# A change to a kernel

A Trainium2 kernel in Tile for eight cores. Each change is traced through the code before it is run; then its result is given, and at the end why.

## The inputs

From the reference program:

~~~python
D_MODEL = 1024
BATCH = 1
SEQ = 512
DEPTH = 2
N_META = 16
N_MIXERS = 2
EXPAND = 2
D_INNER = EXPAND * D_MODEL
RMS_EPS = 1e-6
N_RWKV_LAYERS = (DEPTH + 1) // 2
N_MLA_LAYERS = DEPTH // 2
RWKV_HEAD = 64
RWKV_HEADS = D_INNER // RWKV_HEAD
DECAY_LORA = 64
AAA_LORA = 64
RWKV_WIDTHS = (D_INNER, D_INNER, D_INNER, D_INNER, DECAY_LORA, AAA_LORA)
N_LERP = len(RWKV_WIDTHS)
RWKV_IN = sum(RWKV_WIDTHS)
GN_EPS = 64e-5
MLA_HEADS = 16
QK_NOPE = 128
QK_ROPE = 64
V_HEAD = 128
Q_LORA = 512
KV_LORA = 256
MLA_IN = Q_LORA + KV_LORA + QK_ROPE + D_INNER
ROPE_THETA = 10000.0
Q_BLOCK = 128
kernel_name = "hybrid_rwkv7_mla_meta_sandwich"
_drawn_inputs = setup_float32
def setup_float32(seed: int = 0) -> dict:
    key = jax.random.key(0)
    ks = jax.random.split(key, 24)
    f32 = jnp.float32
    nrm = lambda k, shape, s: jax.random.normal(k, shape, f32) * s
    NR, NM = N_RWKV_LAYERS, N_MLA_LAYERS
    return {
        "x": nrm(ks[0], (BATCH, SEQ, D_MODEL), 1.0),
        "meta_tokens": nrm(ks[1], (N_META, D_MODEL), 1.0),
        "norm_pre": 1.0 + nrm(ks[2], (DEPTH, D_MODEL), 0.02),
        "norm_post": 1.0 + nrm(ks[3], (DEPTH, D_MODEL), 0.02),
        "rwkv_mu": jax.random.uniform(ks[4], (NR, N_LERP, D_MODEL), f32),
        "rwkv_w_in": nrm(ks[5], (NR, D_MODEL, RWKV_IN), D_MODEL ** -0.5),
        "rwkv_w0": -2.0 + nrm(ks[6], (NR, D_INNER), 0.5),
        "rwkv_w2": nrm(ks[7], (NR, DECAY_LORA, D_INNER), 0.5 * DECAY_LORA ** -0.5),
        "rwkv_a0": nrm(ks[8], (NR, D_INNER), 0.1),
        "rwkv_a2": nrm(ks[9], (NR, AAA_LORA, D_INNER), 0.5 * AAA_LORA ** -0.5),
        "rwkv_k_k": 0.85 + nrm(ks[10], (NR, D_INNER), 0.05),
        "rwkv_k_a": 1.0 + nrm(ks[11], (NR, D_INNER), 0.05),
        "rwkv_r_k": nrm(ks[12], (NR, D_INNER), 0.1),
        "rwkv_ln_w": 1.0 + nrm(ks[13], (NR, D_INNER), 0.02),
        "rwkv_ln_b": nrm(ks[14], (NR, D_INNER), 0.02),
        "rwkv_w_out": nrm(ks[15], (NR, D_INNER, D_MODEL), D_INNER ** -0.5),
        "mla_w_in": nrm(ks[16], (NM, D_MODEL, MLA_IN), D_MODEL ** -0.5),
        "mla_q_norm": 1.0 + nrm(ks[17], (NM, Q_LORA), 0.02),
        "mla_w_q_up": nrm(ks[18], (NM, Q_LORA, MLA_HEADS * (QK_NOPE + QK_ROPE)), Q_LORA ** -0.5),
        "mla_kv_norm": 1.0 + nrm(ks[19], (NM, KV_LORA), 0.02),
        "mla_w_kv_up": nrm(ks[20], (NM, KV_LORA, MLA_HEADS * (QK_NOPE + V_HEAD)), KV_LORA ** -0.5),
        "mla_w_out": nrm(ks[21], (NM, D_INNER, D_MODEL), D_INNER ** -0.5),
    }
def setup_float32(seed=0):
    import zlib
    import numpy as np
    out = dict(_drawn_inputs(seed))
    spreads = {}
    factors = {'rwkv_k_k': 3.247,
     'rwkv_ln_w': 2.969,
     'mla_q_norm': 5.321,
     'mla_kv_norm': 3.479,
     'rwkv_ln_b': 3.634}
    for name, (base, spread) in spreads.items():
        noise = np.random.default_rng([zlib.crc32(name.encode()), seed]).standard_normal(out[name].shape)
        drawn = base * np.exp(spread * noise) if base else spread * noise
        out[name] = __import__('jax').numpy.asarray(drawn.astype(out[name].dtype))
    for name, factor in factors.items():
        out[name] = (out[name] * factor).astype(out[name].dtype)
    return out
def setup_inputs():
    return {k: jnp.asarray(v).astype(jnp.bfloat16) for k, v in setup_float32(0).items()}
~~~

## The kernel

This version passes the check below. Parts that the changes do not touch are left out, as marked.

~~~python
import math
import numpy as np
import ml_dtypes
import concourse.bass as bass
import concourse.tile as tile
from concourse import mybir
F = mybir.dt.float32
B = mybir.dt.bfloat16
U16 = mybir.dt.uint16
A = mybir.AluOpType
# ... lines 11 to 17 stand in the diff
        "rwkv_w0": (None, S8),
        "rwkv_w2": (None, None, S8),
        "rwkv_a0": (None, S8),
        "rwkv_a2": (None, None, S8),
        "rwkv_k_k": (None, S8),
        "rwkv_k_a": (None, S8),
        "rwkv_r_k": (None, S8),
        "rwkv_ln_w": (None, S8),
# ... lines 26 to 29 left out
def _consts():
    cols = {}
    parts = []
    off = 0
    def add(name, a):
        nonlocal off
        cols[name] = (off, a.shape[1])
# ... lines 37 to 53 left out
    add("cen", np.eye(128) - bd / 64.0)
    add("i64", np.eye(128)[:, :64] + np.eye(128)[:, 64:])
    ncol1 = off
    add("cmask", np.where(i[:, None] >= i[None, :], 0.0, -1e30))
    half = 32
    inv = np.exp(-math.log(10000.0) * np.arange(half, dtype=np.float32) / half)
    pos = np.arange(16, 528, dtype=np.float32)
    ang = pos[None, :] * inv[:, None]
# ... lines 62 to 74 stand in the diff
    cols, ncol1, big, pk = _consts()
    cdram = nc.inline_tensor(big, name="kconst")
    pkdram = nc.inline_tensor(pk, name="kropek")
    pid = nc.partition_id()
    from contextlib import ExitStack
    es = ExitStack()
    cp = es.enter_context(tc.sbuf_pool(name="cp", bufs=1))
    NC_ = big.shape[1]
    cst = cp.tile([128, NC_], B, name="cst")
    def C(name, lo=0, hi=None):
        o, w = cols[name]
        return cst[:, o + lo:o + (w if hi is None else hi)]
# ... lines 87 to 106 stand in the diff
    SY.dma_start(out=wl[:], in_=win[:, :, 8192:8320])
    wa2 = pp_.tile([128, 2, 256], B, name="wa2")
# ... lines 109 to 125 stand in the diff
    V.memset(epsc[:], 1e-6)
    dummy = cp.tile([128, 1], F, name="dummy")
    krz = cp.tile([128, 2, 528], B, name="krz")
    mwin = ins["mla_w_in"][0].rearrange("(k p) n -> p k n", p=128)
    wqu = ins["mla_w_q_up"][0].rearrange("(k p) (h c) -> p k h c", p=128, h=2)
    wq = cp.tile([128, 4, 2, 128], B, name="wq")
    wqr = cp.tile([128, 4, 2, 64], B, name="wqr")
    wqs = cp.tile([128, 4, 2, 64], B, name="wqs")
    for h in range(2):
        SY.dma_start(out=wq[:, :, h, :], in_=wqu[:, :, h, 0:128])
        SY.dma_start(out=wqr[:, :, h, :], in_=wqu[:, :, h, 128:192])
    wkv = cp.tile([128, 2, 2, 256], B, name="wkv")
    SY.dma_start(out=wkv[:], in_=ins["mla_w_kv_up"][0].rearrange("(k p) (h c) -> p k h c", p=128, h=2))
    pc = cp.tile([128, 116], F, name="pc")
    yt = cp.tile([128, 8, 2, 66], B, name="yt")
    with ExitStack() as p1:
        sp = p1.enter_context(tc.sbuf_pool(name="sp", bufs=1))
        ps = p1.enter_context(tc.psum_pool(name="ps", bufs=1))
        def pt(tag, bufs, shape=(128, 512), dt=F):
            return ps.tile(list(shape), dt, tag=tag, bufs=bufs, name=tag)
        pp = pt("pj", 2, (128, 128), B)
        PE.transpose(pp[:, 0:128], prow[:], ident)
        V.tensor_copy(out=pc[:, 14:78], in_=pp[:, 0:64])
        def late_params():
            pp = pt("pj", 2, (128, 128), B)
            PE.transpose(pp[:, 0:128], prob[:], ident)
            V.tensor_copy(out=pc[:, 0:14], in_=pp[:, 0:14])
            V.tensor_copy(out=pc[:, 78:84], in_=pp[:, 16:22])
            V.tensor_scalar(out=pc[:, 100:116], in0=pp[:, 22:38], scalar1=0.5, scalar2=None, op0=A.mult)
            V.tensor_scalar(out=pc[:, 84:88], in0=pc[:, 0:4], scalar1=0.5, scalar2=None, op0=A.mult)
            V.tensor_scalar(out=pc[:, 88:90], in0=pc[:, 6:8], scalar1=0.5, scalar2=None, op0=A.mult)
            V.tensor_scalar(out=pc[:, 90:92], in0=pc[:, 6:8], scalar1=-0.5, scalar2=1.0, op0=A.mult, op1=A.add)
            for m in range(2):
                V.tensor_scalar(out=rkb[:, m, :], in0=C("bd"), scalar1=pc[:, 8 + m:9 + m], scalar2=None, op0=A.mult)
# ... lines 160 to 295 stand in the diff
            kr = ht("kr", [128, 2, 272], F)
            sq = ht("sq", [128, 2, 272])
            kp = ht("kp", [128, 2, 272], F)
            for m in range(2):
# ... lines 300 to 306 stand in the diff
                yield
            lnk = ht("lnk", [128, 2, 272], F)
            for m in range(2):
                p2 = pt("pj", 2)
                PE.matmul(p2[:, 0:NT], C("bd"), sq[:, m, 0:NT], start=True, stop=True)
                V.tensor_scalar(out=lnk[:, m, 0:NT], in0=p2[:, 0:NT], scalar1=1e-24, scalar2=None, op0=A.max)
# ... lines 313 to 325 stand in the diff
                        V.tensor_tensor_scan(out=cc[si][:, m, c, 1:n + 1], data0=ones[:, 0:n], data1=thw[:, m, o + c * n:o + (c + 1) * n], initial=0.0, op0=A.add, op1=A.add)
                mid = n // 2
                V.tensor_tensor(out=ce[si][:], in0=cc[si][:], in1=cc[si][:, :, :, mid:mid + 1].to_broadcast([128, 2, nch, n + 1]), op=A.subtract)
                SC.activation(out=Ep[si][:, :, :, 1:n + 2], in_=ce[si][:], func=AF.Exp, scale=-K0)
                SC.activation(out=En[si][:], in_=ce[si][:, :, :, 1:n + 1], func=AF.Exp, scale=K0)
# ... lines 331 to 340 stand in the diff
            Kt = [ht(f"Kt_{n}", [128, 2, nch, n], bufs=2) for si, (o, nch, n) in enumerate(segs)]
            for si, (o, nch, n) in enumerate(segs):
                def sg(t):
                    return t[:, :, o:o + nch * n].rearrange("p m (c n) -> p m c n", n=n)
                V.scalar_tensor_tensor(out=AR[si][:, :, :, 0, :], in0=sg(kr), scalar=-1.0, in1=Ep[si][:, :, :, 1:n + 1], op0=A.mult, op1=A.mult)
                V.tensor_tensor(out=Kt[si][:], in0=sg(kp), in1=En[si][:], op=A.mult)
                PO.tensor_tensor(out=Bt[si][:], in0=sg(bv_), in1=En[si][:], op=A.mult)
# ... lines 348 to 354 stand in the diff
                yield
            vb = ht("vb", [128, 2, 272], bufs=2)
# ... lines 357 to 366 stand in the diff
                V.tensor_tensor(out=bo[:, m, 0:NT], in0=p2[:, 0:NT], in1=vb[:, m, 0:NT], op=A.mult)
                yield
# ... lines 369 to 386 stand in the diff
            yield
        CH = [(0, 0, 0, 16, 0), (0, 1, 0, 128, 16), (0, 1, 1, 128, 144), (1, 0, 0, 128, 0), (1, 0, 1, 128, 128)]
        K = {}
        def chunk_gen(ci):
# ... lines 391 to 407 stand in the diff
                r0, r1 = 64 * q, 64 * q + 64
                p3 = pt("ch", 4, (128, 2, 2, 32))
                for m in range(2):
                    for b in blk:
                        PE.matmul(p3[b, 0, m, 0:bw], AR[r0:r1, m, c, 0, b], Bt[r0:r1, m, c, b], start=True, stop=True)
                        PE.matmul(p3[b, 1, m, 0:bw], Bt[r0:r1, m, c, b], AR[r0:r1, m, c, 0, b], start=True, stop=True)
                p1 = pt("ch", 4, (128, 2, 2, 128))
# ... lines 415 to 419 left out
            for q in range(2):
                r0, r1 = 64 * q, 64 * q + 64
# ... lines 422 to 445 left out
            def akv():
                pa = pt("ch", 4, (128, 4, 64))
                for q in range(2):
                    for m in range(2):
                        PE.matmul(pa[0:n, 2 * m + q, :], s2f[0:n, 2 * q + m, 0, 0:n], vtok[0:n, (2 * m + q) * 64:(2 * m + q + 1) * 64], start=True, stop=True)
                SC.copy(out=rhs[0:n, :, 1, :], in_=pa[0:n, :, :])
            side = [tok_copies, akv]
            lv = [b for b in (2, 4, 8, 16) if 2 * b <= n]
            for b in lv:
                px = pt("ch", 4, (128, 4, 32))
# ... lines 456 to 462 stand in the diff
                for k_ in blk:
                    PE.matmul(pq[k_, :, :, 0:bw], ident[k_, k_], TT[k_, :, :, 0:bw], start=True, stop=True)
                for h in range(4):
# ... lines 466 to 472 stand in the diff
                yield
# ... lines 474 to 487 stand in the diff
                        sc, sr = slice(32 * c_, 32 * c_ + 32), slice(32 * r_, 32 * r_ + 32)
                        PE.matmul(px[sr, h, :], s1f[sc, h, 0, sr], TT[sc, 0, h, :], start=True, stop=True)
                V.tensor_copy(out=x3[32:64], in_=px[32:64])
                SC.copy(out=x3[96:128], in_=px[96:128])
                yield
                for h in range(4):
                    PE.matmul(pq[32:64, 0, h, :], TT[32:64, 1, h, :], x3[32:64, h, :], start=True, stop=True)
                for h in range(4):
                    for c_, r_ in ((0, 1), (2, 3)):
                        sc, sr = slice(32 * c_, 32 * c_ + 32), slice(32 * r_, 32 * r_ + 32)
                        PE.matmul(pq[sc, 1, h, :], x3[sr, h, :], TT[sr, 1, h, :], start=True, stop=True)
                V.tensor_copy(out=T6[32:64, :, 0:32], in_=pq[32:64, 0, :, :])
                SC.copy(out=TF[64:96, :, 96:128], in_=pq[64:96, 1, :, :])
                V.tensor_copy(out=TF[0:32, :, 32:64], in_=pq[0:32, 1, :, :])
                yield
# ... lines 503 to 509 stand in the diff
                for h in range(4):
                    PE.matmul(pq[0:64, h, :], x6[64:128, h, :], TF[64:128, h, 64:128], start=True, stop=True)
                V.tensor_copy(out=TF[0:64, :, 64:128], in_=pq[0:64])
                yield
            while not d["v"]:
                yield
# ... lines 516 to 525 left out
            if not first:
# ... lines 527 to 539 left out
                MT = mt[ci - 1]
                for q in range(2):
                    V.tensor_tensor(out=MT[64 * q:64 * q + 64, :, 64 * q:64 * q + 64], in0=pm[64 * q:64 * q + 64], in1=C("i64")[64 * q:64 * q + 64].unsqueeze(1).to_broadcast([64, 2, 64]), op=A.add)
                yield
            K[ci] = dict(WU=WU, s1f=s1f, s2f=s2f, vtok=vtok, bkt=bkt, G=G)
        def tail_gen(ci):
            hf, si, c, n, to = CH[ci]
# ... lines 547 to 553 stand in the diff
                f = sp.tile([128, 2], F, tag="sf", bufs=2, name="sf")
                V.tensor_tensor(out=f[:], in0=fe, in1=d["fm"][si][:, :, c], op=A.mult)
                Sn = sp.tile([128, 2, 128], B, tag="S", bufs=2, name="Sn")
                V.tensor_scalar(out=Sn[:, 0, :], in0=pS[:, 0, :], scalar1=f[:, 0:1], scalar2=None, op0=A.mult)
                V.tensor_scalar(out=Sn[:, 1, :], in0=pS[:, 1, :], scalar1=f[:, 1:2], scalar2=None, op0=A.mult)
                state["S"] = Sn
            S = state["S"]
# ... lines 561 to 588 left out
            bo, gh = d["bo"], d["gh"]
            for m in range(2):
                V.scalar_tensor_tensor(out=yn[:, m, 0:n], in0=yn[:, m, 0:n], scalar=col(10 + m), in1=bo[:, m, to:to + n], op0=A.mult, op1=A.add)
                dst = yt[:, :, m, 0:2] if first else yt[:, 2 * ci - 2:2 * ci, m, 2:66]
# ... lines 593 to 595 left out
        done = set()
        def task(name, gen, ready):
            return dict(name=name, gen=gen, ready=ready, live=None)
        def load_gen():
            nonlocal wc, wg, wp, wout
            es_r.close()
            wp = es.enter_context(tc.sbuf_pool(name="wp", bufs=1, side="right", reuse_waits="tile"))
            wc = wp.tile([128, 8, 1024], B, name="wc")
            for i in range(2):
                SY.dma_start(out=wc[:, 4 * i:4 * i + 4, 0:832], in_=mwin[:, 4 * i:4 * i + 4, 0:832])
# ... lines 606 to 611 stand in the diff
                PO.tensor_copy(out=wc[:, :, 928 + 64 * d:960 + 64 * d], in_=wc[:, :, 768:800])
            yield
# ... lines 614 to 619 stand in the diff
            task("t3", lambda: tail_gen(3), lambda: {"c3", "t2", "p1"} <= done),
            task("t4", lambda: tail_gen(4), lambda: {"c4", "t3"} <= done),
# ... lines 622 to 634 stand in the diff
                    if not t["ready"]():
                        continue
                    t["live"] = t["gen"]()
                for _ in range(STEPS.get(t["name"], 1)):
                    try:
                        next(t["live"])
                    except StopIteration:
# ... lines 642 to 649 stand in the diff
        inc = cc.remote_dma_broadcast_einops(yr[:].rearrange("p r m t -> p r (m t)"), yt[:].rearrange("p s m t -> p s (m t)"), remote_sem=recv, rearrange="R P S F -> S P R F")
        cc.wait_inc(recv, inc, acquire=[yr[:]])
    with ExitStack() as p2:
        sp = p2.enter_context(tc.sbuf_pool(name="sp2", bufs=1, reuse_waits="tile"))
        ps = p2.enter_context(tc.psum_pool(name="ps2", bufs=1, reuse_waits="tile"))
        def pt(tag, bufs, shape=(128, 512), dt=F):
            return ps.tile(list(shape), dt, tag=tag, bufs=bufs, name=tag)
        def st(name, shape, dt=B, bufs=1, tag=None):
            return sp.tile(shape, dt, name=name, tag=tag or name, bufs=bufs)
        def cb(i, n, t):
# ... lines 660 to 669 stand in the diff
            ars(dummy[:], epsc[:], 1.0)
            pm = [pt("pg", 2, (128, 4, t)) for _ in range(2)]
            for n in range(8):
                for k in range(16):
                    PE.matmul(pm[n // 4][:, n % 4, :], w[:, k, n * 128:(n + 1) * 128], rhs(k), start=(k == 0), stop=(k == 15))
            mn = st(f"mn{li}", [128, 8, t], F)
            sq = st(f"msq{li}", [128, 8, t])
            pr = pt("po0", 1, (128, t))
# ... lines 678 to 697 left out
        pr = pt("po0", 1, (128, 66))
        for n in range(8):
            PE.matmul(pr[:], ones_b[:], sq1[:, n, :], start=(n == 0), stop=(n == 7))
        r1 = st("rr1", [128, 66], F)
# ... lines 702 to 706 left out
        pcs = [pt("pg", 2, (128, 4, 66)) for _ in range(2)]
        for n in (4, 5, 6, 7, 0, 1, 2, 3):
            for k in range(8):
                PE.matmul(pcs[n // 4][:, n % 4, :], wc[:, k, n * 128:(n + 1) * 128], u2[:, k, :], start=(k == 0), stop=(k == 7))
        csq = st("csq", [128, 6, 66])
        cg = st("cg", [128, 6, 66], F)
        cT = st("cT", [128, 7, 66])
# ... lines 714 to 720 stand in the diff
        prc = pt("po0", 1, (128, 2, 66))
        for n in range(2):
            PE.matmul(prc[:, 1, :], ones_b[:], csq[:, 4 + n, :], start=(n == 0), stop=(n == 1))
        for n in range(4):
            PE.matmul(prc[:, 0, :], ones_b[:], csq[:, n, :], start=(n == 0), stop=(n == 3))
# ... lines 726 to 728 left out
        V.tensor_tensor(out=cT[:, 4:6, :], in0=cg[:, 4:6, :], in1=rb(rc[:, 1, :], 2), op=A.mult)
        V.tensor_tensor(out=cT[:, 0:4, :], in0=cg[:, 0:4, :], in1=rb(rc[:, 0, :], 4), op=A.mult)
        cA = sp.tile([128, 8, 7, 66], B, name="cA")
        with tc.collective(replica_groups=GROUPS, shared_outs=[cA[:]], sems=1) as cc:
            (recv,) = cc.sems
            inc = cc.remote_dma_broadcast_einops(cA[:].rearrange("p r k t -> p r (k t)"), cT[:].rearrange("p k t -> p (k t)"), remote_sem=recv, repeat="R p f -> S p R f")
            cc.wait_inc(recv, inc, acquire=[cA[:]])
        wo2 = wp.tile([128, 16, 1024], B, tag="wo", name="wo2")
        PO.tensor_copy(out=wo2[0:1, :, 0:1], in_=cA[0:1, 0, 0, 0:16].unsqueeze(2))
# ... lines 738 to 780 left out
        V.tensor_tensor(out=qr[:], in0=qs[:, 0, :], in1=qs[:, 1, :], op=A.add)
# ... lines 782 to 788 left out
        scale = (128 + 64) ** -0.5
        def att_gen(i, h):
            nk = 128 * (i + 1)
            lo = 512 - nk
# ... lines 793 to 803 left out
            P = st("P", [128, 528], bufs=3)
# ... lines 805 to 824 left out
        live = []
# ... lines 826 to 835 left out
        with tc.collective(replica_groups=GROUPS, shared_outs=[orv[:]], sems=1) as cc:
            (recv,) = cc.sems
            inc = cc.remote_dma_broadcast_einops(orv[:].rearrange("p r m t -> p r (m t)"), ot[:].rearrange("p s m t -> p s (m t)"), remote_sem=recv, rearrange="R P S F -> S P R F")
            cc.wait_inc(recv, inc, acquire=[orv[:]])
        og = st("og", [128, 16, 64])
        V.tensor_tensor(out=og[:], in0=orv[:].rearrange("p r m t -> p (r m) t"), in1=gT[:], op=A.mult)
# ... lines 842 to 849 left out
        fa = wp.tile([64, 8, 1024], B, tag="wg", name="fa")
        with tc.collective(replica_groups=GROUPS, shared_outs=[fa[:]], sems=1) as cc:
            (recv,) = cc.sems
            inc = cc.remote_dma_broadcast_einops(fa[:], fb[:], remote_sem=recv, repeat="R p f -> S p R f")
            cc.wait_inc(recv, inc, acquire=[fa[:]])
        SY.dma_start(out=outs[0][0].rearrange("(r p) d -> p r d", p=64), in_=fa[:])
    es.close()
~~~

## The check

Each version is built for the chip and then run in the instruction-level simulator with its race detector on. The run must end, and the outputs must be finite and agree with the reference within bounds. A version can fail by a data race, a semaphore race, a deadlock, NaN or inf, wrong values, a read of memory that it has not written, or a refusal by the build. The simulator fills memory that was never written with NaN and refuses most reads of bytes that still belong to an earlier tile. Tile gives a tile its slot at its first write; tiles of one tag take their slots in the order in which the code first writes them, while other ready work may be reordered; a deadlock over slots is found when the kernel is built.

## Change 1, to the kernel above

~~~diff
--- before.py
+++ after.py
@@ -11,7 +11,6 @@
 AF = mybir.ActivationFunctionType
 AX = mybir.AxisListType
 GROUPS = [list(range(8))]
-DBG = None
 S8 = ("core_a", "core_b", "hbm")
 def input_shard_spec():
     return {
@@ -62,13 +61,21 @@
     add("cosq", np.tile(np.cos(ang), (4, 1)))
     add("sinq", np.tile(np.concatenate([-np.sin(ang), np.sin(ang)], axis=0), (2, 1)))
     big = np.concatenate(parts, axis=1).astype(ml_dtypes.bfloat16)
-    pk = np.zeros((8, 128, 2, 66), np.float32)
+    pk = np.zeros((8, 128, 4, 66), np.float32)
     for r in range(8):
         p = np.concatenate([2 * r + np.arange(2), 16 + 64 * r + np.arange(64)]).astype(np.float32)
         an = inv[:, None] * p[None, :]
-        pk[r, :, 0] = np.tile(np.cos(an), (4, 1))
-        pk[r, :, 1] = np.tile(np.concatenate([-np.sin(an), np.sin(an)], axis=0), (2, 1))
-    return cols, ncol1, big, pk.astype(ml_dtypes.bfloat16).reshape(8 * 128, 132)
+        pk[r, :, 2] = np.tile(np.cos(an), (4, 1))
+        pk[r, :, 3] = np.tile(np.concatenate([-np.sin(an), np.sin(an)], axis=0), (2, 1))
+        for c in range(66):
+            t = int(p[c])
+            cur = 71 + t if t < 16 else t - 16 - 63 * r
+            pk[r, cur, 0, c] = 1.0
+            pk[r, cur, 1, c] -= 1.0
+            if t > 0:
+                t -= 1
+                pk[r, 71 + t if t < 16 else t - 16 - 63 * r, 1, c] += 1.0
+    return cols, ncol1, big, pk.astype(ml_dtypes.bfloat16).reshape(8 * 128, 264)
 def kernel(tc: tile.TileContext, ins: dict, outs: list) -> None:
     nc = tc.nc
     V, SC, PE, PO, SY = nc.vector, nc.scalar, nc.tensor, nc.gpsimd, nc.sync
@@ -87,20 +94,18 @@
     ident = C("ident")
     es_r = ExitStack()
     pp_ = es_r.enter_context(tc.sbuf_pool(name="pp", bufs=1, side="right"))
-    xt = [pp_.tile([128, 1024], B, name=f"xt{i}") for i in range(5)]
+    xo = pp_.tile([128, 1024], B, name="xo")
+    selr = cp.tile([128, 264], B, name="selr")
+    SY.dma_start(out=xo[0:71, :], in_=ins["x"][0, bass.ds(pid * 63, 71), :])
+    SC.dma_start(out=xo[71:87, :], in_=ins["meta_tokens"][:, :])
+    SY.dma_start(out=selr[:], in_=pkdram[bass.ds(pid * 128, 128), :])
     prow = cp.tile([128, 128], B, name="prow")
     prob = cp.tile([128, 128], B, name="prob")
     V.memset(prow[:], 0.0)
     V.memset(prob[:], 0.0)
-    SY.dma_start(out=xt[1][:], in_=ins["x"][0, 0:128, :])
-    SY.dma_start(out=xt[0][0:16, :], in_=ins["meta_tokens"][:, :])
-    SY.dma_start(out=xt[2][:], in_=ins["x"][0, 128:256, :])
-    SC.dma_start(out=cst[:, 0:ncol1], in_=cdram[:, 0:ncol1])
     SC.dma_start(out=prow[48:64, :], in_=ins["norm_pre"][:, :].rearrange("s (k p) -> (s k) p", p=128))
     SC.dma_start(out=prow[0:48, :], in_=ins["rwkv_mu"][0].rearrange("s (k p) -> (s k) p", p=128))
-    pr = [("rwkv_w0", 0), ("rwkv_a0", 2), ("rwkv_k_k", 4), ("rwkv_k_a", 6), ("rwkv_r_k", 8), ("rwkv_ln_w", 10), ("rwkv_ln_b", 12)]
-    for nm, r in pr:
-        PO.dma_start(out=prob[r:r + 2, :], in_=ins[nm][0].rearrange("(m p) -> m p", p=128))
+    SC.dma_start(out=cst[:, 0:ncol1], in_=cdram[:, 0:ncol1])
     win = ins["rwkv_w_in"][0].rearrange("(k p) n -> p k n", p=128)
     wl = pp_.tile([128, 8, 128], B, name="wl")
     wsec = {s: pp_.tile([128, 8, 256], B, name=f"wsec{s}") for s in (3, 1, 0, 2)}
@@ -109,17 +114,17 @@
     V.memset(wa2[:], 0.0)
     SY.dma_start(out=wa2[0:64, 0, :], in_=ins["rwkv_w2"][0])
     SY.dma_start(out=wa2[64:128, 1, :], in_=ins["rwkv_a2"][0])
-    for s in (1, 0, 2, 3):
+    for s in (1, 0):
         SY.dma_start(out=wsec[s][:], in_=win[:, :, bass.ds(pid * 256 + 2048 * s, 256)])
-        if s in (1, 0):
-            i = 3 if s == 1 else 4
-            SY.dma_start(out=xt[i][:], in_=ins["x"][0, (i - 1) * 128:i * 128, :])
+    pr = [("rwkv_w0", 0), ("rwkv_a0", 2), ("rwkv_k_k", 4), ("rwkv_k_a", 6), ("rwkv_r_k", 8), ("rwkv_ln_w", 10), ("rwkv_ln_b", 12)]
+    for nm, r in pr:
+        SY.dma_start(out=prob[r:r + 2, :], in_=ins[nm][0].rearrange("(m p) -> m p", p=128))
+    for s in (2, 3):
+        SY.dma_start(out=wsec[s][:], in_=win[:, :, bass.ds(pid * 256 + 2048 * s, 256)])
     SY.dma_start(out=prob[16:20, :], in_=ins["mla_q_norm"][0].rearrange("(m p) -> m p", p=128))
     SY.dma_start(out=prob[20:22, :], in_=ins["mla_kv_norm"][0].rearrange("(m p) -> m p", p=128))
     SY.dma_start(out=prob[22:38, :], in_=ins["norm_post"][:, :].rearrange("s (k p) -> (s k) p", p=128))
     SY.dma_start(out=cst[:, ncol1:], in_=cdram[:, ncol1:])
-    ropek = cp.tile([128, 132], B, name="ropek")
-    SY.dma_start(out=ropek[:], in_=pkdram[bass.ds(pid * 128, 128), :])
     hT = cp.tile([128, 8, 66], B, name="hT")
     ones_b = cp.tile([128, 128], B, name="ones_b")
     epsc = cp.tile([128, 1], F, name="epsc")
@@ -160,136 +165,130 @@
         rkb = cp.tile([128, 2, 128], B, name="rkb")
         def col(i):
             return pc[:, i:i + 1]
-        t2 = [sp.tile([128, 2, 4, 32], B, name=f"t2_{i}") for i in range(3)]
-        t64 = [sp.tile([64, 4, 64], B, name=f"t64_{i}") for i in range(2)]
-        ttf = [sp.tile([128, 4, 128], B, name=f"ttf_{i}") for i in range(2)]
+        t2 = [sp.tile([128, 2, 4, 32], B, name=f"t2_{i}") for i in range(5)]
+        t64 = [sp.tile([64, 4, 64], B, name=f"t64_{i}") for i in range(4)]
+        ttf = [sp.tile([128, 4, 128], B, name=f"ttf_{i}") for i in range(4)]
         mt = [sp.tile([128, 2, 128], B, name=f"mt_{i}") for i in range(4)]
-        for i in range(3):
+        ones = ones_b
+        V.memset(ones[:], 1.0)
+        SC.activation(out=dummy[:], in_=epsc[:], func=AF.Abs_reciprocal_sqrt)
+        NR = 87
+        ss = sp.tile([128, 2], F, name="ss")
+        rs = sp.tile([128, 2], F, name="rs")
+        scr = pp_.tile([128, 1024], B, tag="tm", bufs=2, name="scr")
+        V.scalar_tensor_tensor(out=scr[0:NR, 0:512], in0=xo[0:NR, 0:512], scalar=1.0, in1=xo[0:NR, 0:512], op0=A.mult, op1=A.mult, accum_out=ss[0:NR, 0:1])
+        SC.activation(out=scr[0:NR, 512:1024], in_=xo[0:NR, 512:1024], func=AF.Square, accum_out=ss[0:NR, 1:2])
+        V.tensor_scalar(out=rs[0:NR, 0:1], in0=ss[0:NR, 0:1], scalar1=1.0 / 1024, scalar2=1e-6, op0=A.mult, op1=A.add)
+        SC.activation(out=rs[0:NR, 1:2], in_=ss[0:NR, 1:2], func=AF.Abs_reciprocal_sqrt, bias=rs[0:NR, 0:1], scale=1.0 / 1024)
+        dh = pp_.tile([128, 132], B, name="dh")
+        dl = pp_.tile([128, 132], B, name="dl")
+        V.tensor_scalar(out=dh[0:NR, :], in0=selr[0:NR, 0:132], scalar1=rs[0:NR, 1:2], scalar2=None, op0=A.mult)
+        V.scalar_tensor_tensor(out=dl[0:NR, :], in0=selr[0:NR, 0:132], scalar=rs[0:NR, 1:2], in1=dh[0:NR, :], op0=A.mult, op1=A.subtract)
+        uo = pp_.tile([128, 544], F, tag="lnk", bufs=2, name="uo")[:, 0:528].rearrange("p (k t) -> p k t", t=66)
+        dxo = pp_.tile([128, 544], F, tag="lnk", bufs=2, name="dxo")[:, 0:528].rearrange("p (k t) -> p k t", t=66)
+        for j, (k0, k1) in enumerate(((0, 3), (3, 6), (6, 8))):
+            nk = k1 - k0
+            pu = pt("ch", 4, (128, 3, 132))
+            for k in range(k0, k1):
+                PE.matmul(pu[:, k - k0, :], xo[0:NR, k * 128:(k + 1) * 128], dh[0:NR, :], start=True, stop=False)
+                PE.matmul(pu[:, k - k0, :], xo[0:NR, k * 128:(k + 1) * 128], dl[0:NR, :], start=False, stop=True)
+            pre = pc[:, 62 + k0:62 + k1].unsqueeze(2).to_broadcast([128, nk, 66])
+            V.tensor_tensor(out=dxo[:, k0:k1, :], in0=pu[:, 0:nk, 66:132], in1=pre, op=A.mult)
+            for k in range(k0, k1):
+                SC.activation(out=uo[:, k, :], in_=pu[:, k - k0, 0:66], func=AF.Copy, scale=col(62 + k))
+        XM = pp_.tile([128, 4, 8, 66], B, name="XM")
+        XL = pp_.tile([128, 2, 8, 66], B, name="XL")
+        LOM = pp_.tile([128, 66], B, name="LOM")
+        XS = [pp_.tile([128, 8, 8, 66], B, name=f"XS{s}") for s in range(4)]
+        LO = pp_.tile([128, 8, 66], B, name="LO")
+        def olerp(dst, s):
+            for k in range(8):
+                V.scalar_tensor_tensor(out=dst[:, k, :], in0=dxo[:, k, :], scalar=col(14 + s * 8 + k), in1=uo[:, k, :], op0=A.mult, op1=A.add)
+        def olerp_p(dst, s):
+            tm = pp_.tile([128, 8, 66], F, tag="tm", bufs=2, name="tm")
+            PO.tensor_tensor(out=tm[:], in0=dxo, in1=pc[:, 14 + s * 8:22 + s * 8].unsqueeze(2).to_broadcast([128, 8, 66]), op=A.mult)
+            PO.tensor_tensor(out=dst, in0=tm[:], in1=uo, op=A.add)
+        olerp(XM[:, 1], 1)
+        olerp(XL[:, 0], 4)
+        olerp(XL[:, 1], 5)
+        pl = pt("pj", 2)
+        for k in range(8):
+            PE.matmul(pl[0:64, 0:66], wl[:, k, 0:64], XL[:, 0, k, :], start=(k == 0), stop=(k == 7))
+        for k in range(8):
+            PE.matmul(pl[64:128, 0:66], wl[:, k, 64:128], XL[:, 1, k, :], start=(k == 0), stop=(k == 7))
+        SC.activation(out=LOM[0:64, :], in_=pl[0:64, 0:66], func=AF.Tanh)
+        SC.copy(out=LOM[64:128, :], in_=pl[64:128, 0:66])
+        olerp(XM[:, 0], 0)
+        with tc.collective(replica_groups=GROUPS, shared_outs=[t[:] for t in XS] + [LO[:]], sems=5) as cc:
+            def send(i, dst, src):
+                inc = cc.remote_dma_broadcast_einops(dst, src, remote_sem=cc.sems[i], repeat="R p f -> S p R f")
+                return lambda t: cc.wait_inc(cc.sems[i], inc, acquire=[t[:]])
+            def send_x(i, s):
+                return send(i, XS[s][:].rearrange("p r k t -> p r (k t)"), XM[:, s].rearrange("p k t -> p (k t)"))
+            w1 = send_x(0, 1)
+            olerp_p(XM[:, 2], 2)
+            wlo = send(1, LO[:], LOM[:])
+            w0 = send_x(2, 0)
+            olerp_p(XM[:, 3], 3)
+            w2 = send_x(3, 2)
+            w3 = send_x(4, 3)
+            w1(XS[1])
+            wlo(LO)
+            w0(XS[0])
+            w2(XS[2])
+            w3(XS[3])
+        for i in range(5):
             PO.tensor_copy(out=t2[i][:].rearrange("p a h t -> p (a h) t"), in_=C("i32").unsqueeze(1).to_broadcast([128, 8, 32]))
         for i in range(4):
             PO.memset(mt[i][:], 0.0)
-        for i in range(2):
+        for i in range(4):
             PO.memset(t64[i][:], 0.0)
             PO.memset(ttf[i][:], 0.0)
-        ones = ones_b
-        PO.memset(ones[:], 1.0)
-        ss = sp.tile([128, 5], F, name="ss")
-        rs = sp.tile([128, 5], F, name="rs")
-        scr = pp_.tile([128, 1024], B, tag="xs", bufs=2, name="scr")
-        scv = pp_.tile([128, 1024], B, tag="xs", bufs=2, name="scv")
-        V.memset(ss[:], 1.0)
-        for i in range(5):
-            n = 16 if i == 0 else 128
-            if i in (1, 3):
-                V.scalar_tensor_tensor(out=scv[0:n, :], in0=xt[i][0:n, :], scalar=1.0, in1=xt[i][0:n, :], op0=A.mult, op1=A.mult, accum_out=ss[0:n, i:i + 1])
-            else:
-                SC.activation(out=scr[0:n, :], in_=xt[i][0:n, :], func=AF.Square, accum_out=ss[0:n, i:i + 1])
-        diag = []
-        dlo = []
-        for (lo_, hi_) in ((0, 3), (3, 5)):
-            V.tensor_scalar(out=rs[:, lo_:hi_], in0=ss[:, lo_:hi_], scalar1=1.0 / 1024, scalar2=1e-6, op0=A.mult, op1=A.add)
-            SC.activation(out=rs[:, lo_:hi_], in_=rs[:, lo_:hi_], func=AF.Abs_reciprocal_sqrt)
-            for i in range(lo_, hi_):
-                n = 16 if i == 0 else 128
-                d = pp_.tile([128, 128], B, name=f"diag{i}")
-                dl = pp_.tile([128, 128], B, name=f"dlo{i}")
-                V.tensor_scalar(out=d[0:n, :], in0=ident[0:n, :], scalar1=rs[0:n, i:i + 1], scalar2=None, op0=A.mult)
-                V.scalar_tensor_tensor(out=dl[0:n, :], in0=ident[0:n, :], scalar=rs[0:n, i:i + 1], in1=d[0:n, :], op0=A.mult, op1=A.subtract)
-                diag.append(d)
-                dlo.append(dl)
-        wl2 = pp_.tile([128, 8, 128], B, name="wl2")
-        def scale_lora():
-            for s_ in range(2):
-                V.tensor_tensor(out=wl2[:, :, 64 * s_:64 * s_ + 64], in0=wl[:, :, 64 * s_:64 * s_ + 64], in1=pc[:, 14 + (4 + s_) * 8:14 + (5 + s_) * 8].unsqueeze(2).to_broadcast([128, 8, 64]), op=A.mult)
+        late_params()
+        for j in range(2):
+            ph = pt("pj", 2, (128, 4, 66))
+            for k in range(4):
+                PE.matmul(ph[:, k, :], xo[0:NR, (4 * j + k) * 128:(4 * j + k + 1) * 128], selr[0:NR, 0:66], start=True, stop=True)
+            SC.copy(out=hT[:, 4 * j:4 * j + 4, :], in_=ph[:])
         geps = sp.tile([128, 1], F, name="geps")
         PO.memset(geps[:], 64e-5)
         HALF = [
-            dict(T0=0, NT=272, toks=[(0, 0, 16), (1, 16, 128), (2, 144, 128)], segs=[(0, 1, 16), (16, 2, 128)]),
-            dict(T0=272, NT=256, toks=[(3, 0, 128), (4, 128, 128)], segs=[(0, 2, 128)]),
+            dict(T0=0, NT=272, reg=[(0, 16, 0, 8, 0, 2), (16, 272, 0, 4, 2, 66)], segs=[(0, 1, 16), (16, 2, 128)]),
+            dict(T0=272, NT=256, reg=[(0, 256, 4, 8, 2, 66)], segs=[(0, 2, 128)]),
         ]
-        ulast = sp.tile([128, 8, 1], F, name="ulast")
         Sst = sp.tile([128, 2, 128], B, tag="S", bufs=2, name="S0")
         PO.memset(Sst[:], 0.0)
         state = dict(S=Sst)
         K0 = math.exp(-0.5) * 0.5
         D = [None, None]
-        LB = {0: (1, 3, 5, 7), 1: (3, 5, 7), 2: (1, 3, 5, 7), 3: (1, 2, 3, 5, 6, 7)}
         def proj_gen(hf):
             H = HALF[hf]
             NT = H["NT"]
-            def ht(tag, shape, dt=B, bufs=1):
+            def ht(tag, shape, dt=B, bufs=2):
                 return (sp if tag[:2] in ("AR", "Bt", "Kt", "vb", "bo", "gh", "ys", "fe", "fm") else pp_).tile(shape, dt, tag=tag, bufs=bufs, name=f"{tag}{hf}")
-            uT = ht("uT", [128, 8, 274], F, bufs=2)
-            dx = ht("dx", [128, 8, 272], F, bufs=2)
-            ub = ht("ub", [128, 8, 272], bufs=2)
-            db = ht("db", [128, 8, 272], bufs=2)
-            if hf == 0:
-                PO.memset(uT[:, :, 1:2], 0.0)
-            else:
-                PO.tensor_copy(out=uT[:, :, 1:2], in_=ulast[:])
-            for k in range(8):
-                pu = pt("pj", 2)
-                for (ti, off, n) in H["toks"]:
-                    PE.matmul(pu[:, off:off + n], xt[ti][0:n, k * 128:(k + 1) * 128], diag[ti][0:n, 0:n], start=True, stop=False)
-                    PE.matmul(pu[:, off:off + n], xt[ti][0:n, k * 128:(k + 1) * 128], dlo[ti][0:n, 0:n], start=False, stop=True)
-                SC.activation(out=uT[:, k, 2:2 + NT], in_=pu[:, 0:NT], func=AF.Copy, scale=col(62 + k))
-                (V if hf == 0 else PO).tensor_tensor(out=dx[:, k, 0:NT], in0=uT[:, k, 1:1 + NT], in1=uT[:, k, 2:2 + NT], op=A.subtract)
-                if hf == 0:
-                    V.tensor_copy(out=ub[:, k, 0:NT], in_=uT[:, k, 2:2 + NT])
-                else:
-                    SC.activation(out=ub[:, k, 0:NT], in_=pu[:, 0:NT], func=AF.Copy, scale=col(62 + k))
-                PO.tensor_copy(out=db[:, k, 0:NT], in_=dx[:, k, 0:NT])
-                yield
-            if hf == 0:
-                scale_lora()
-                late_params()
-            if hf == 0:
-                PO.tensor_copy(out=ulast[:], in_=uT[:, :, 273:274])
-            def lerp_b(s, xs, k):
-                tm = ht("tm", [128, 272], F, bufs=2)
-                SC.activation(out=tm[:, 0:NT], in_=dx[:, k, 0:NT], func=AF.Copy, scale=col(14 + s * 8 + k))
-                PO.tensor_tensor(out=xs[:, k, 0:NT], in0=tm[:, 0:NT], in1=uT[:, k, 2:2 + NT], op=A.add)
-            def lerp(s):
-                xs = ht("xs", [128, 8, 272], bufs=2)
-                for k in range(8):
-                    if k in LB[s]:
-                        lerp_b(s, xs, k)
-                        continue
-                    V.scalar_tensor_tensor(out=xs[:, k, 0:NT], in0=dx[:, k, 0:NT], scalar=col(14 + s * 8 + k), in1=uT[:, k, 2:2 + NT], op0=A.mult, op1=A.add)
-                return xs
-            pl = pt("pj", 2)
-            for k in range(8):
-                PE.matmul(pl[:, 0:NT], wl[:, k, :], ub[:, k, 0:NT], start=(k == 0), stop=False)
-            for k in range(8):
-                PE.matmul(pl[:, 0:NT], wl2[:, k, :], db[:, k, 0:NT], start=False, stop=(k == 7))
-            lo = ht("lo", [128, 272])
-            SC.activation(out=lo[0:64, 0:NT], in_=pl[0:64, 0:NT], func=AF.Tanh)
-            SC.copy(out=lo[64:128, 0:NT], in_=pl[64:128, 0:NT])
-            yield
-            xk = lerp(1)
-            yield
+            def pmm(p, pairs):
+                for (a, b, r0, r1, c0, c1) in H["reg"]:
+                    for i, (w, x) in enumerate(pairs):
+                        PE.matmul(p[:, a:b], w, x[:, r0:r1, c0:c1], start=(i == 0), stop=(i == len(pairs) - 1))
+            def proj(s, m):
+                p = pt("pj", 2)
+                pmm(p, [(wsec[s][:, k, m * 128:(m + 1) * 128], XS[s][:, :, k, :]) for k in range(8)])
+                return p
             thw = ht("thw", [128, 2, 272], F)
             tha = ht("tha", [128, 2, 272], F)
             for m in range(2):
                 pz = pt("pj", 2)
-                PE.matmul(pz[:, 0:NT], wa2[:, 0, m * 128:(m + 1) * 128], lo[:, 0:NT], start=True, stop=True)
+                pmm(pz, [(wa2[:, 0, m * 128:(m + 1) * 128], LO[:])])
                 SC.activation(out=thw[:, m, 0:NT], in_=pz[:, 0:NT], func=AF.Tanh, bias=col(84 + m), scale=0.5)
                 pa = pt("pj", 2)
-                PE.matmul(pa[:, 0:NT], wa2[:, 1, m * 128:(m + 1) * 128], lo[:, 0:NT], start=True, stop=True)
+                pmm(pa, [(wa2[:, 1, m * 128:(m + 1) * 128], LO[:])])
                 SC.activation(out=tha[:, m, 0:NT], in_=pa[:, 0:NT], func=AF.Tanh, bias=col(86 + m), scale=0.5)
                 yield
-            def proj(s, m, xs):
-                p = pt("pj", 2)
-                for k in range(8):
-                    PE.matmul(p[:, 0:NT], wsec[s][:, k, m * 128:(m + 1) * 128], xs[:, k, 0:NT], start=(k == 0), stop=(k == 7))
-                return p
             gh = ht("gh", [128, 2, 272], F, bufs=2)
             def g_part():
-                xg = lerp(3)
-                yield
-                tg = ht("tg", [128, 2, 272], F)
+                tg = ht("thw", [128, 2, 272], F)
                 for m in range(2):
-                    p = proj(3, m, xg)
+                    p = proj(3, m)
                     SC.activation(out=tg[:, m, 0:NT], in_=p[:, 0:NT], func=AF.Tanh, scale=0.5)
                     V.scalar_tensor_tensor(out=gh[:, m, 0:NT], in0=tg[:, m, 0:NT], scalar=1.0, in1=p[:, 0:NT], op0=A.add, op1=A.mult)
                     yield
@@ -300,7 +299,7 @@
                 V.tensor_scalar(out=kp[:, m, 0:NT], in0=tha[:, m, 0:NT], scalar1=col(88 + m), scalar2=col(90 + m), op0=A.mult, op1=A.add)
                 PO.tensor_scalar(out=tha[:, m, 0:NT], in0=tha[:, m, 0:NT], scalar1=0.5, scalar2=0.5, op0=A.mult, op1=A.add)
             for m in range(2):
-                p = proj(1, m, xk)
+                p = proj(1, m)
                 SC.activation(out=sq[:, m, 0:NT], in_=p[:, 0:NT], func=AF.Square, scale=col(4 + m))
                 V.tensor_scalar(out=kr[:, m, 0:NT], in0=p[:, 0:NT], scalar1=col(4 + m), scalar2=None, op0=A.mult)
                 V.tensor_tensor(out=kp[:, m, 0:NT], in0=kp[:, m, 0:NT], in1=p[:, 0:NT], op=A.mult)
@@ -313,13 +312,13 @@
             SC.activation(out=lnk[:, :, 0:NT], in_=lnk[:, :, 0:NT], func=AF.Abs_reciprocal_sqrt)
             yield
             segs = H["segs"]
-            cc = [ht(f"cc_{n}", [128, 2, nch, n + 1], F) for si, (o, nch, n) in enumerate(segs)]
-            ce = [ht(f"ce_{n}", [128, 2, nch, n + 1], F) for si, (o, nch, n) in enumerate(segs)]
             Ep = [ht(f"Ep_{n}", [128, 2, nch, n + 2], F) for si, (o, nch, n) in enumerate(segs)]
             En = [ht(f"En_{n}", [128, 2, nch, n], F) for si, (o, nch, n) in enumerate(segs)]
             fe = [ht(f"fe_{n}", [128, 2, nch], F, bufs=2) for si, (o, nch, n) in enumerate(segs)]
             fm = [ht(f"fm_{n}", [128, 2, nch], F, bufs=2) for si, (o, nch, n) in enumerate(segs)]
             for si, (o, nch, n) in enumerate(segs):
+                cc = {si: ht(f"cc_{n}", [128, 2, nch, n + 1], F, 1)}
+                ce = {si: ht(f"ce_{n}", [128, 2, nch, n + 1], F, 1)}
                 PO.memset(cc[si][:, :, :, 0:1], 0.0)
                 for m in range(2):
                     for c in range(nch):
@@ -331,10 +330,8 @@
                 SC.activation(out=fe[si][:].unsqueeze(3), in_=ce[si][:, :, :, n:n + 1], func=AF.Exp, scale=-K0)
                 SC.activation(out=fm[si][:].unsqueeze(3), in_=cc[si][:, :, :, n // 2:n // 2 + 1], func=AF.Exp, scale=-K0)
                 yield
-            xr = lerp(0)
-            yield
             V.tensor_tensor(out=kr[:, :, 0:NT], in0=kr[:, :, 0:NT], in1=lnk[:, :, 0:NT], op=A.mult)
-            bv_ = ht("thw", [128, 2, 272], F)
+            bv_ = ht("bv", [128, 2, 272], F, 1)
             PO.tensor_tensor(out=bv_[:, :, 0:NT], in0=kr[:, :, 0:NT], in1=tha[:, :, 0:NT], op=A.mult)
             AR = [ht(f"AR_{n}", [128, 2, nch, 2, n], bufs=2) for si, (o, nch, n) in enumerate(segs)]
             Bt = [ht(f"Bt_{n}", [128, 2, nch, n], bufs=2) for si, (o, nch, n) in enumerate(segs)]
@@ -348,7 +345,7 @@
             yield
             rk = ht("rk", [128, 2, 272])
             for m in range(2):
-                p = proj(0, m, xr)
+                p = proj(0, m)
                 for si, (o, nch, n) in enumerate(segs):
                     V.tensor_tensor(out=AR[si][:, m, :, 1, :], in0=p[:, o:o + nch * n].rearrange("p (c n) -> p c n", n=n), in1=Ep[si][:, m, :, 2:n + 2], op=A.mult)
                 V.tensor_tensor(out=rk[:, m, 0:NT], in0=p[:, 0:NT], in1=kp[:, m, 0:NT], op=A.mult)
@@ -357,10 +354,8 @@
             bo = ht("bo", [128, 2, 272], F, bufs=2)
             D[hf] = dict(AR=AR, Bt=Bt, Kt=Kt, vb=vb, bo=bo, gh=gh, fe=fe, fm=fm, g=False, v=False)
             yield
-            xv = lerp(2)
-            yield
             for m in range(2):
-                p = proj(2, m, xv)
+                p = proj(2, m)
                 SC.copy(out=vb[:, m, 0:NT], in_=p[:, 0:NT])
                 p2 = pt("pj", 2)
                 PE.matmul(p2[:, 0:NT], rkb[:, m, :], rk[:, m, 0:NT], start=True, stop=True)
@@ -369,18 +364,8 @@
             D[hf]["v"] = True
             yield from g_part()
             D[hf]["g"] = True
-            if DBG and hf == 0:
-                for nm, t in (("uT", uT), ("thw", thw), ("tha", tha), ("kr", kr), ("kp", kp), ("vb", vb), ("gh", gh), ("bo", bo)):
-                    DBG(nm, t)
         def side_gen():
             PO.memset(krz[:], 0.0)
-            hown = pp_.tile([66, 1024], B, tag="xs", bufs=2, name="hown")
-            SY.dma_start(out=hown[0:2, :], in_=ins["meta_tokens"][bass.ds(pid * 2, 2), :])
-            SY.dma_start(out=hown[2:66, :], in_=ins["x"][0, bass.ds(pid * 64, 64), :])
-            ph = pt("pj", 2, (128, 8, 66), B)
-            for k in range(8):
-                PE.transpose(ph[:, k, :], hown[:, k * 128:(k + 1) * 128], ident[0:66, 0:66])
-            V.tensor_copy(out=hT[:], in_=ph[:])
             for h in range(2):
                 PO.tensor_copy(out=wqs[:, :, h, 0:32], in_=wqr[:, :, h, 32:64])
                 PO.tensor_copy(out=wqs[:, :, h, 32:64], in_=wqr[:, :, h, 0:32])
@@ -391,17 +376,16 @@
             hf, si, c, n, to = CH[ci]
             d = D[hf]
             AR, Bt, Kt, vb = d["AR"][si], d["Bt"][si], d["Kt"][si], d["vb"]
-            pb = 2 if n == 16 else ci % 2
             first = n == 16
             bw = min(n, 32)
             blk = [slice(i * bw, (i + 1) * bw) for i in range(n // bw)]
-            def ct(tag, shape, dt=B, bufs=3):
+            def ct(tag, shape, dt=B, bufs=4):
                 return sp.tile(shape, dt, tag=f"{tag}_{n}", bufs=1 if first else bufs, name=tag)
             s1 = ct("s1", [128, 2, 2, 2, n])
             s2 = ct("s2", [128, 2, 2, 2, n])
             s1f = s1[:].rearrange("p q m a t -> p (q m) a t")
             s2f = s2[:].rearrange("p q m a t -> p (q m) a t")
-            TT = t2[pb]
+            TT = t2[ci]
             mk = C("m2").rearrange("p (a t) -> p a t", a=2)[0:n, :, 0:n].unsqueeze(1).to_broadcast([n, 2, 2, n])
             mb1 = C("mb1").bitcast(U16).rearrange("p (a t) -> p a t", a=2)[0:n, :, 0:bw].unsqueeze(2).to_broadcast([n, 2, 2, bw])
             for q in range(2):
@@ -456,7 +440,7 @@
                 for h in range(4):
                     for k_ in blk:
                         PE.matmul(px[k_, h, 0:bw], s1f[k_, h, 0, k_], TT[k_, 0, h, 0:bw], start=True, stop=True)
-                X = ct("X", [128, 4, 32], bufs=2)
+                X = ct("X", [128, 4, 32], bufs=4)
                 V.tensor_tensor(out=X[0:n, :, 0:bw], in0=px[0:n, :, 0:bw], in1=C(f"mb{b}")[0:n, 0:bw].unsqueeze(1).to_broadcast([n, 4, bw]), op=A.mult)
                 yield
                 pq = pt("ch", 4, (128, 2, 4, 32))
@@ -466,7 +450,7 @@
                     for k_ in blk:
                         PE.matmul(pq[k_, 0, h, 0:bw], TT[k_, 1, h, 0:bw], X[k_, h, 0:bw], start=False, stop=True, skip_group_check=True)
                         PE.matmul(pq[k_, 1, h, 0:bw], X[k_, h, 0:bw], TT[k_, 1, h, 0:bw], start=False, stop=True, skip_group_check=True)
-                TT = ct("TT", [128, 2, 4, 32], bufs=4)
+                TT = ct("TT", [128, 2, 4, 32], bufs=8)
                 SC.copy(out=TT[0:n, :, :, 0:bw], in_=pq[0:n, :, :, 0:bw])
                 if side and d["v"]:
                     side.pop(0)()
@@ -474,14 +458,14 @@
             if first:
                 TF = TT[:, 1]
             else:
-                T6, TF = t64[pb], ttf[pb]
+                T6, TF = t64[ci - 1], ttf[ci - 1]
                 for i in range(4):
                     s_ = slice(32 * i, 32 * i + 32)
                     PO.tensor_copy(out=TF[s_, :, s_], in_=TT[s_, 1, :, :])
                     if i < 2:
                         PO.tensor_copy(out=T6[s_, :, s_], in_=TT[s_, 0, :, :])
                 px = pt("ch", 4, (128, 4, 32))
-                x3 = ct("x3", [128, 4, 32], bufs=2)
+                x3 = ct("x3", [128, 4, 32], bufs=4)
                 pq = pt("ch", 4, (128, 2, 4, 32))
                 for h in range(4):
                     for c_, r_ in ((0, 1), (2, 3)):
@@ -503,7 +487,7 @@
                 px = pt("ch", 4, (128, 4, 64))
                 for h in range(4):
                     PE.matmul(px[64:128, h, :], s1f[0:64, h, 0, 64:128], T6[:, h, :], start=True, stop=True)
-                x6 = ct("x6", [128, 4, 64], bufs=2)
+                x6 = ct("x6", [128, 4, 64], bufs=4)
                 V.tensor_copy(out=x6[64:128], in_=px[64:128])
                 yield
                 pq = pt("ch", 4, (128, 4, 64))
@@ -547,7 +531,6 @@
             d = D[hf]
             k_ = K[ci]
             WU, s1f, s2f, vtok, bkt, G = (k_[x] for x in ("WU", "s1f", "s2f", "vtok", "bkt", "G"))
-            pb = 2 if n == 16 else ci % 2
             first = n == 16
             if not first:
                 pS, fe = state["pS"], state["fe"]
@@ -606,6 +589,9 @@
             wout = wp.tile([128, 16, 1024], B, tag="wo", name="wout")
             for i in range(4):
                 SY.dma_start(out=wout[:, 4 * i:4 * i + 4, :], in_=ins["rwkv_w_out"][0].rearrange("(k p) n -> p k n", p=128)[:, 4 * i:4 * i + 4, :])
+            wg = wp.tile([128, 8, 2048], B, tag="wg", name="wg")
+            for i in range(4):
+                SY.dma_start(out=wg[:, 2 * i:2 * i + 2, :], in_=mwin[:, 2 * i:2 * i + 2, 832:2880])
             PO.tensor_copy(out=wc[:, :, 832:896], in_=wc[:, :, 768:832])
             for d in range(2):
                 PO.tensor_copy(out=wc[:, :, 896 + 64 * d:928 + 64 * d], in_=wc[:, :, 800:832])
@@ -614,6 +600,7 @@
         wc = wg = wp = wout = None
         tasks = [
             task("p0", lambda: proj_gen(0), lambda: True),
+            task("p1", lambda: proj_gen(1), lambda: True),
             task("t0", lambda: tail_gen(0), lambda: "c0" in done and D[0]["g"]),
             task("t1", lambda: tail_gen(1), lambda: {"c1", "t0"} <= done),
             task("t2", lambda: tail_gen(2), lambda: {"c2", "t1"} <= done),
@@ -622,13 +609,12 @@
             task("c0", lambda: chunk_gen(0), lambda: D[0] is not None),
             task("c1", lambda: chunk_gen(1), lambda: D[0] is not None),
             task("c2", lambda: chunk_gen(2), lambda: D[0] is not None),
-            task("c3", lambda: chunk_gen(3), lambda: D[1] is not None and "c1" in done),
-            task("c4", lambda: chunk_gen(4), lambda: D[1] is not None and {"c2", "t1"} <= done),
-            task("p1", lambda: proj_gen(1), lambda: D[0] is not None),
+            task("c3", lambda: chunk_gen(3), lambda: D[1] is not None),
+            task("c4", lambda: chunk_gen(4), lambda: D[1] is not None),
             task("side", side_gen, lambda: "p1" in done),
             task("load", load_gen, lambda: "p1" in done),
         ]
-        STEPS = {"p1": 2, "p0": 2}
+        STEPS = {}
         while tasks:
             for t in list(tasks):
                 if t["live"] is None:
@@ -642,8 +628,6 @@
                         tasks.remove(t)
                         done.add(t["name"])
                         break
-        if DBG:
-            DBG("yt", yt)
     yr = cp.tile([128, 8, 2, 66], B, name="yr")
     with tc.collective(replica_groups=GROUPS, shared_outs=[yr[:]], sems=1) as cc:
         (recv,) = cc.sems
@@ -660,10 +644,6 @@
             return pc[:, i:i + n].unsqueeze(2).to_broadcast([128, n, t])
         def rb(r, n):
             return r.unsqueeze(1).to_broadcast([128, n, r.shape[-1]])
-        wg = wp.tile([128, 8, 2048], B, tag="wg", name="wg")
-        SC.copy(out=wg[0:1, :, 0:1], in_=yr[0:1, :, 0, 0:1])
-        for i in range(4):
-            SY.dma_start(out=wg[:, 2 * i:2 * i + 2, :], in_=mwin[:, 2 * i:2 * i + 2, 832:2880])
         def ars(dst, src, scale):
             SC.activation(out=dst, in_=src, func=AF.Abs_reciprocal_sqrt, bias=epsc[:], scale=scale)
         def out_proj(rhs, t, w, pb, hres, dsts, npc, li):
@@ -714,7 +694,7 @@
         kro = st("kro", [128, 2, 66], F)
         SC.activation(out=csq[:, 4:6, :], in_=pcs[1][:, 0:2, :], func=AF.Square)
         V.tensor_tensor(out=cg[:, 4:6, :], in0=pcs[1][:, 0:2, :], in1=cb(82, 2, 66), op=A.mult)
-        V.tensor_tensor(out=kro[:], in0=pcs[1][:, 2:4, :], in1=ropek[:].rearrange("p (a t) -> p a t", a=2), op=A.mult)
+        V.tensor_tensor(out=kro[:], in0=pcs[1][:, 2:4, :], in1=selr[:, 132:264].rearrange("p (a t) -> p a t", a=2), op=A.mult)
         V.tensor_tensor(out=cT[:, 6, :], in0=kro[:, 0, :], in1=kro[:, 1, :], op=A.add)
         SC.activation(out=csq[:, 0:4, :], in_=pcs[0][:], func=AF.Square)
         V.tensor_tensor(out=cg[:, 0:4, :], in0=pcs[0][:], in1=cb(78, 4, 66), op=A.mult)
~~~

### Trace

1. Hunks in order.
- `DBG` goes.
- `pk` grows to four 66-column planes.
- `xt` becomes `xo` (87 rows) plus `selr`, and the DMAs are reordered.
- `ropek` goes.
- `t2`, `t64` and `ttf` become 5, 4 and 4 tiles.
- The norm and lerp run on each core's own 66 tokens, followed by a five-semaphore collective into `XS` and `LO`.
- `hT` comes from matmuls.
- `proj_gen` reads `XS`/`LO` through `pmm`. Its default bufs is 2, and `cc`, `ce` and `bv` have 1.
- Chunk bufs rise.
- The tasks `p1`, `c3` and `c4` start earlier.
- `wg` loads in `load_gen`.
- Rope reads `selr[:, 132:264]`.

2. `pk` indices. Core r loads x rows 63r..63r+70; core 7 loads 441..511, inside 512. Column j+2 is token 16+64r+j, so `cur` = r+j, which is 0..63 for core 0, 3..66 for core 3 and 7..70 for core 7. For j=0 the previous token is row r-1. On core 0 it is t=15, row 86, the last meta row. Meta token 0 keeps only -1, so its difference is -u, as the zeroed `uT` column gave. Plane 1 is previous minus current, the sign the old `dx` had. Cos and sin sit in planes 2 and 3, which are columns 132:264.

3. Are any of rows 87..127 of `xo`, `ss`, `rs`, `dh` or `dl` read? Every use is `[0:NR]` with NR=87, and the DMAs fill 0..70 and 71..86. `selr` is fully loaded. No unwritten byte enters.

4. Norm. `rs[:,0:1]` = ss0/1024+1e-6. The activation adds ss1/1024 through scale and takes the reciprocal root. `dh` plus `dl` is the high and low split that `diag` and `dlo` used. `pc` columns 14..77 come from the `prow` transpose before this point, so `col(62+k)` and `col(14+...)` are ready.

5. PSUM of `pu`: 3*132*4 = 1584 bytes, one bank, three uses of four `ch` slots. Each k opens with `start=True` and closes before the next opens. The Trainium skill's PSUM page says the flag clears bits and not data, so completed columns stay. `pl` writes partitions 0:64 and then 64:128. These are separate quadrants and legal column starts. VectorE and ScalarE both read `pu`; Tile orders accesses to a bank within a tensor.

6. Tags. `tm` holds `scr` (2048 bytes) and two `tm` tiles (2112) in two slots; the third takes the slot of `scr`, which is done by then. `lnk` holds `uo` and `dxo`, then one `lnk` per half. The last reads of `uo` and `dxo` are in `olerp_p(XM[:, 3], 3)`, earlier in the program. No cycle.

7. Collective. XS[1], LO, XS[0], XS[2] and XS[3] use sems 0, 1, 2, 3 and 4, one transfer each, so no wait can be met by another transfer's increments. All sends precede the first wait, and each `wait_inc` acquires its own destination. `XM[:, 2]` and `XM[:, 3]` are written before their sends are issued. `repeat` with "R p f -> S p R f" has the operand ranks of the `cA` and `fa` calls. GpSimd operands in `olerp_p` are all SBUF.

8. `pmm`. Half 0: columns 0:16 from 8 cores × 2, and 16:272 from cores 0..3 × 64 = 256. Half 1: cores 4..7, 256 columns. Token order matches `CH`. Each region runs its full k group before the next starts. The moving operand is `[128, 4, 64]` against a flat `[128, 256]` output. The element counts agree at 256; whether the builder wants equal rank is shown by no printed line, so a small doubt stays.

9. Single-slot tags with `p0` and `p1` interleaved. `cc_128` and `ce_128` are written and last read between two yields (scan, subtract, Exp, `fe`, `fm`, yield). `bv` is written and read by `Bt` before the next yield. The other half's tile comes only after its release in program order. `tg` in tag `thw` takes a slot whose scan reads come earlier. Each half holds `pj` banks only inside one step.

10. Does `load_gen` close `pp_` while `p0` still needs it? It is ready once `p1` is done. The yields of `p1` are 2 (thw), 2 (k), 1, 1 segment, 1, 2 (r), 1, 2 (v), 2 (g) = 14, so it stops in round 15. `p0` has two segments, hence 15 yields. It stands before `p1` in the list and reaches yield 15 in round 15, after `gh` for m=1. Its last step only sets `D[0]["g"]`. All its `pp_` instructions are traced before `es_r.close()`, and the tiles of `p0` that chunks and tails need (`AR`, `Bt`, `Kt`, `vb`, `bo`, `gh`, `fe`, `fm`) live in `sp`. `hown` is gone from `side_gen`.

11. Chunks now run four together. `s1`, `s2` and the default `ct` tags have 4 slots for c1..c4, one tile each, so c3 and c4 need no tail to finish. `X` has 4 slots; one per chunk is live across a yield. `TT` has 8, at most one old and one new per chunk. `t2[ci]` covers 0..4 and `t64[ci - 1]` covers 0..3. In the printed steps `px` and `pq` are read before the yield that follows their matmuls. Lines 422 to 445 and the tail's banks are left out.

12. Space of `pp_`. Loads: xo 2048, wl 2048, wsec 16384, wa2 1024. Exchange: XM 4224, XL 2112, XS 33792, LO 1056. Doubled fp32 tags `thw`, `tha`, `kr`, `kp` and `lnk` take 21760. The rest, mainly `tm`, `sq`, `rk`, `bv`, `Ep`, `En`, `cc` and `ce`, is about 25 KB. The total is near 109 KB. `sp`, mainly chunk tiles, is roughly 81 KB and `cp` roughly 20 KB, which stays well below the 208 KiB the skill's SBUF page gives.

13. `wg` loses its gating `SC.copy` from `yr`, which only delayed the load. Its bytes come from the closed `pp_`, and `reuse_waits="tile"` holds the DMA until the tiles on those bytes are released. `fa` shares tag `wg` after its last use. `hT` is a one-hot matmul copied to bf16, so it is exact; `late_params` follows all `prob` loads.

14. Weighing. No certain fault was met. The riskiest new access is the reuse of `pp_` by `wp` while `p0` is unfinished; the yield inside `g_part`'s loop, followed only by `D[hf]["g"] = True`, closes it. The flat matmul output and unseen bank lifetimes leave minor build risk. The forecast is a pass.

Verdict before the run: it passes the check (chance of passing: 77 in 100).

### Result

The version passed the check.

## Why change 1 passed

A near version deadlocked:

~~~text
concourse.bass_interp.DeadlockException: Deadlock detected!
Tile sq1_417 (needed by I-432, InstActivation from kernel.py::303) is waiting for a slot of tag 'sq' of pool 'pp' (bufs=1); all of that tag's slots are held by sq0_389.
Tile sf_2516 (needed by I-2517, InstTensorTensor from kernel.py::538) is waiting for a slot of tag 'sf' (without tag= or offset=, a tile's tag is its name) of pool 'sp' (bufs=2); all of that tag's slots are held by sf_2438, sf_2477.
Tile pj_468 (needed by I-469, InstMatmult from kernel.py::310) is waiting for a slot of tag 'pj' (without tag= or offset=, a tile's tag is its name) of pool 'ps' (bufs=2); all of that tag's slots are held by pj_423, pj_455.
[cut]
~~~

From that version to this one (the hunks that bear on the fault; 7 others are left out):

~~~diff
--- before.py
+++ after.py
@@ -294,5 +294,5 @@
                     yield
             kr = ht("kr", [128, 2, 272], F)
-            sq = ht("sq", [128, 2, 272], bufs=1)
+            sq = ht("sq", [128, 2, 272])
             kp = ht("kp", [128, 2, 272], F)
             for m in range(2):
~~~

The easiest place to break is the slot count of tiles that stay live across a `yield` now that `p0` and `p1` advance in turn. `sq` is written in the `proj(1, m)` loop and read only after later yields, by `PE.matmul(p2[:, 0:NT], C("bd"), sq[:, m, 0:NT], ...)`. In between, `p1` writes its own `sq`.

The near version had `bufs=1` there. Its message says sq1_417, needed by activation I-432, waits while sq0_389 holds the only slot. It also says pj_468, needed by matmul I-469, waits while pj_423 and pj_455 hold both `pj` slots.

The cycle follows from the message and the code: line 303 is the Square activation and line 310 the norm matmul. `p1`'s projection banks cannot be released until its Square activations have read them, and those wait for `sq0`. `sq0` is released only after `p0`'s norm matmul, which needs a `pj` bank. The `sf` wait is likely a consequence.

The rule comes from the section on the check and the message: a slot is taken at first write, in code order within a tag, and held until its writers and readers finish. Here `def ht(tag, shape, dt=B, bufs=2)` and `sq = ht("sq", [128, 2, 272])` give each half a slot. `lnk` and `rk` also outlive a yield and have two. `cc`, `ce` and `bv` keep one, but each is written and last read between two yields. Which of the other edits was needed alone is not run.

On a chip. No chip run of this version is shown, and a pass in the simulator leaves that open.

The trace in hindsight. The forecast was right. Step 9 decided it: it tested the one-slot tags against the yields and found `cc_128`, `ce_128` and `bv` contained. It did not follow `sq`, `lnk` or `rk`, which cross yields and depend on two slots. Step 12 only listed some of those tags as doubled, for space, so the closest risk was closed only in part, and step 14 ranked the reuse of `pp_` first instead. Recounted, the 14 and 15 yields, the selector rows and the roughly 109 KB of `pp_` hold. Step 12's "well below" is too strong: its own figures of 109, 81 and 20 KB add up to about 210 KB against 208 KiB, which is about 213 KB. Steps 11 and 14 rested partly on left-out lines for bank lifetimes, and step 8 left open the `[128, 4, 64]` operand against a flat output. The pass settles both for the build and the simulator.

To carry over. When two generators that share pool tags are made to advance in turn, list every tile written before a `yield` and read after it. Check that its tag has a slot for each generator, since a blocked reader also keeps its PSUM slot.
